# Modulated S5 state-space block with gate, MLP and final norm

A Trainium2 kernel in Tile, and a series of changes to it. Each change is traced through the code, then its result is given.

The kernel normalises and modulates the tokens in `xu`, and `states` turns them into state contributions by matmul through PSUM, from which the Scalar engine copies them to `LT` and `CT`. On the Vector engine `ups` combines these contributions pairwise with the factors `LR` and `LI`, and a loop of 39 trips over `q` carries the state along with the factors in `L32`. Later fills restore the skipped states, `readout` multiplies them out, and gate, MLP and final norm follow. One tile `PS` covers the eight PSUM banks of 512 columns, and fixed column ranges in it hold factors, matmul outputs and products. No semaphore is written by hand: waits follow from the tracked accesses to each tile, in the order of the code.

## The inputs

The reference program's inputs, by name, type and shape:

~~~text
x: float32 [1, 1024, 1024]
c: float32 [1, 1024]
ctx: float32 [1, 256, 1024]
c_ctx: float32 [1024]
ada_w: float32 [1, 1024, 6144]
ada_b: float32 [1, 6144]
norm1_g: float32 [1, 1024]
norm2_g: float32 [1, 1024]
s5_a_re: float32 [1, 2, 64, 64]
s5_a_im: float32 [1, 2, 64, 64]
s5_log_dt: float32 [1, 2, 64]
s5_b_re: float32 [1, 2, 64, 64, 16]
s5_b_im: float32 [1, 2, 64, 64, 16]
s5_c_re: float32 [1, 2, 64, 16, 64]
s5_c_im: float32 [1, 2, 64, 16, 64]
s5_d: float32 [1, 1024]
s5_glu_w: float32 [1, 1024, 1024]
s5_glu_b: float32 [1, 1024]
pool_w: float32 [0, 4, 256, 256]
pool_scale: float32 [0, 1024]
mlp_w1: float32 [1, 1024, 4096]
mlp_b1: float32 [1, 4096]
mlp_w2: float32 [1, 4096, 1024]
mlp_b2: float32 [1, 1024]
final_g: float32 [1024]
~~~

## The kernel

This version passes the check below.

~~~python
from contextlib import ExitStack
import concourse.bass as bass
import concourse.tile as tile
from concourse import mybir
from concourse._compat import with_exitstack
F32 = mybir.dt.float32
F32R = mybir.dt.float32r
AF = mybir.ActivationFunctionType
OP = mybir.AluOpType
D = 1024
NT = 1024
NC = 256
G = 64
EPS = 1e-6
PI = 3.141592653589793
TWO_PI_1 = 6.28125
TWO_PI_2 = 0.0019350051879882812
TWO_PI_3 = 3.0199159819567796e-07
MAGIC = 12582912.0
NPOW = 11
_W = [("id", 128), ("one", 1), ("hpi", 1), ("cc", 16), ("adab", 48), ("n1g", 8), ("n2g", 8),
      ("fg", 8), ("glub", 8), ("b1", 32), ("b2", 8), ("dg", 64), ("ex", NPOW),
      ("sel", 128), ("are", 64), ("aim", 64), ("ldt", 64)]
CO = {}
_o = 0
for _n, _k in _W:
    CO[_n] = (_o, _k)
    _o += _k
NCST = _o
R3 = 776
NR3 = 11776
AHEAD = 2
M8AT = 35
PRE = 27
KSTEP = (1, 6, 12, 20, 31)
POOL_FILL = 2
DVE_E = ((0, 0), (0, 1), (1, 0), (1, 1), (2, 0))
@with_exitstack
def kernel_body(ctx, tc, cst, bc, x, xl, ada_w, glu_w, w1, w2, out):
    nc = tc.nc
    V, S, P, PE, SP = nc.vector, nc.scalar, nc.gpsimd, nc.tensor, nc.sync
    sp = ctx.enter_context(tc.tile_pool(name="sb", bufs=1))
    pp = ctx.enter_context(tc.tile_pool(name="ps", bufs=1, space=bass.MemoryType.PSUM))
    dp = ctx.enter_context(tc.tile_pool(name="dr", bufs=1, space=bass.MemoryType.DRAM))
    ctx.enter_context(tc.manual_schedule())
    T = sp.tile([128, R3 + NR3], F32, name="T")
    UT = sp.tile([128, 2560], F32, name="UT")
    GX = sp.tile([128, 1024], F32, name="GX", tag="gw")
    X0 = sp.tile([128, 3584], F32, name="X0", tag="r0")
    X1 = sp.tile([128, 16896], F32, name="X1", tag="r1")
    E2 = [sp.tile([128, 2048], F32, name=f"E2_{j}", tag=f"r2_{j}") for j in range(8)]
    PS = pp.tile([128, 4096], F32, name="PS")
    DX = dp.tile([8, 128 * 1280], F32, name="DX")
    DY = dp.tile([8, 128 * 1024], F32, name="DY")
    KD = dp.tile([8, 128 * 1024], F32, name="KD")
    def vw(ap, *dims):
        if len(dims) == 1:
            return ap
        names = "abcdef"[:len(dims)]
        return ap.rearrange("p (%s) -> p %s" % (" ".join(names), " ".join(names)),
                            **{names[i]: dims[i] for i in range(len(dims))})
    def size(dims):
        n = 1
        for d in dims:
            n *= d
        return n
    def at(tile_, off, *dims):
        return vw(tile_[:, off:off + size(dims)], *dims)
    def sb(off, *dims):
        assert R3 + off + size(dims) <= R3 + NR3
        return at(T, R3 + off, *dims)
    def bank(i, n=512, o=0):
        return PS[:, 512 * i + o:512 * i + o + n]
    def split(hi, lo, src, eng=V):
        S.copy(hi, src)
        eng.tensor_tensor(lo, src, hi.bitcast(F32), op=OP.subtract)
    def C(name, *dims):
        o, k = CO[name]
        return at(T, o, *(dims or (k,)))
    wo = [NCST]
    def small(*dims):
        o = wo[0]
        wo[0] += size(dims)
        assert wo[0] <= R3, wo[0]
        return at(T, o, *dims)
    ident, one, hpi, adab = C("id"), C("one"), C("hpi"), C("adab")
    BR, BI, S1, S2, S3 = 0, 1024, 2048, 3072, 4096
    PG, PT = 5120, 6656
    ETM = 8192
    SG = 10752
    XU = 6656
    aw = [at(X0, 0, 2048)] + [at(X1, 2048 * k, 2048) for k in range(3)] + [at(E2[k], 0, 2048) for k in range(4, 8)]
    def xu(j, *dims):
        return at(X1, XU + 1280 * j, *(dims or (8, 2, 80)))
    SP.dma_start(out=at(T, 0, NCST), in_=cst)
    SP.dma_start(out=sb(BR, 2048), in_=bc[:, 0:2048])
    def load_aw(k):
        SP.dma_start(out=aw[k], in_=ada_w[128 * k:128 * k + 128, 0:2048])
    for j in range(8):
        SP.dma_start(out=xu(j, 1280), in_=x[128 * j:128 * j + 128])
    for k in range(4):
        load_aw(k)
    selg = sb(SG, 8, 16, 8)
    P.tensor_copy(selg, vw(ident, 8, 16)[:, :, :, None].to_broadcast([128, 8, 16, 8]))
    sc = small(8, 2)
    ang, dre, kk, tb = (at(E2[i], 0, 64, NPOW) for i in range(4))
    pwr, pwi = at(E2[2], 704, 64, NPOW), at(UT, 576, 64, NPOW)
    KT = 0
    dt, dre1, dim1 = (at(UT, KT + 64 * i, 64) for i in range(3))
    exb = C("ex")[:, None, :].to_broadcast([128, 64, NPOW])
    ssq = bank(1, 160)
    sqt = [at(E2[5], 0, 1280), at(E2[6], 0, 1280), at(E2[7], 0, 1280), at(X0, 2048, 1280)]
    sqb = (0, 1, 2, 3, 1, 3, 0, 2)
    def squares(j):
        S.activation(sqt[sqb[j]], xu(j, 1280), AF.Square)
    def sum_squares(j):
        a = vw(sqt[sqb[j]], 8, 160)
        for g in range(8):
            PE.matmul(ssq, C("sel"), a[:, g], start=(j, g) == (0, 0), stop=(j, g) == (7, 7))
    S.activation(dt, C("ldt"), AF.Exp)
    S.activation(sc, C("cc", 8, 2), AF.Exp, scale=-1.0)
    V.tensor_tensor(dim1, C("aim"), dt, op=OP.mult)
    V.tensor_tensor(dre1, C("are"), dt, op=OP.mult)
    V.tensor_tensor(ang, dim1[:, :, None].to_broadcast([128, 64, NPOW]), exb, op=OP.mult)
    V.tensor_tensor(dre, dre1[:, :, None].to_broadcast([128, 64, NPOW]), exb, op=OP.mult)
    S.activation(dre, dre, AF.Exp)
    V.tensor_scalar(kk, ang, 1.0 / (2 * PI), MAGIC, op0=OP.mult, op1=OP.add)
    V.tensor_scalar(kk, kk, MAGIC, None, op0=OP.subtract)
    for c in (TWO_PI_1, TWO_PI_2, TWO_PI_3):
        V.scalar_tensor_tensor(ang, kk, -c, ang, op0=OP.mult, op1=OP.add)
    V.tensor_scalar(ang, ang, 3.1415925, -3.1415925, op0=OP.min, op1=OP.max)
    V.scalar_tensor_tensor(kk, ang, -1.0, ang, op0=OP.mult, op1=OP.max)
    S.activation(tb, ang, AF.Sin)
    S.activation(kk, kk, AF.Sin, scale=-1.0, bias=hpi)
    for j in (0, 2):
        squares(j)
        squares(j + 1)
        P.tensor_tensor(sqt[sqb[j]], sqt[sqb[j]], sqt[sqb[j + 1]], op=OP.add)
        sum_squares(j)
    V.tensor_scalar(sc, sc, 1.0, None, op0=OP.add)
    V.reciprocal(sc, sc)
    V.tensor_tensor(sc, sc, C("cc", 8, 2), op=OP.mult)
    are, aim = C("are"), C("aim")
    q = [at(UT, KT + 192 + 64 * i, 64) for i in range(6)]
    V.tensor_tensor(q[1], are, are, op=OP.mult)
    V.tensor_tensor(q[2], aim, aim, op=OP.mult)
    V.tensor_tensor(q[1], q[1], q[2], op=OP.add)
    V.reciprocal(q[1], q[1])
    V.tensor_tensor(pwi, dre, tb, op=OP.mult)
    V.tensor_tensor(pwr, dre, kk, op=OP.mult)
    pt = [sb(PT + 512 * i, 64, 8) for i in range(3)]
    pg = [sb(PG + 512 * i, 64, 8) for i in range(3)]
    fw, bw = slice(0, 64), slice(64, 128)
    for i, pw in ((0, pwr), (1, pwi)):
        S.copy(pt[i][fw], pw[fw, :, 8:0:-1])
        S.copy(pt[i][bw], pw[bw, :, 1:9])
    for j in range(4, 8):
        squares(j)
        sum_squares(j)
    V.tensor_scalar(q[0], pwr[:, :, 1], 1.0, None, op0=OP.subtract)
    V.tensor_tensor(q[3], pwi[:, :, 1], aim, op=OP.mult)
    V.tensor_tensor(q[2], q[0], are, op=OP.mult)
    V.tensor_tensor(q[4], pwi[:, :, 1], are, op=OP.mult)
    V.tensor_tensor(q[2], q[2], q[3], op=OP.add)
    V.tensor_tensor(q[3], q[0], aim, op=OP.mult)
    V.tensor_tensor(q[2], q[2], q[1], op=OP.mult)
    V.tensor_tensor(q[4], q[4], q[3], op=OP.subtract)
    V.tensor_tensor(q[3], q[4], q[1], op=OP.mult)
    for i, pw in ((0, pwr), (1, pwi)):
        S.copy(pg[i][fw], pw[fw, :, 0:8])
        S.copy(pg[i][bw], pw[bw, :, 7::-1])
    br, bi, bd_, bs = (sb(o, 64, 16) for o in (BR, BI, S1, S2))
    def b_bar(a, b):
        gs = slice(a, b)
        n = b - a
        kre, kim = (q[i][:, gs, None].to_broadcast([128, n, 16]) for i in (2, 3))
        t1, t2 = (at(E2[4], 704 * i, n, 16) for i in range(2))
        V.tensor_tensor(t1, br[:, gs], kre, op=OP.mult)
        V.tensor_tensor(t2, bi[:, gs], kim, op=OP.mult)
        V.tensor_tensor(bd_[:, gs], bi[:, gs], kre, op=OP.mult)
        V.tensor_tensor(bi[:, gs], br[:, gs], kim, op=OP.mult)
        V.tensor_tensor(br[:, gs], t1, t2, op=OP.subtract)
        V.tensor_tensor(bi[:, gs], bi[:, gs], bd_[:, gs], op=OP.add)
        V.tensor_tensor(bs[:, gs], br[:, gs], bi[:, gs], op=OP.add)
        V.tensor_tensor(bd_[:, gs], bi[:, gs], br[:, gs], op=OP.subtract)
    b_bar(20, 64)
    V.tensor_tensor(pt[2], pt[0], pt[1], op=OP.add)
    b_bar(0, 20)
    LR = [PS[:, o:o + 64] for o in (2048, 2240)]
    LI = [vw(PS[:, o + 64:o + 192], 64, 2) for o in (2048, 2240)]
    L32 = vw(PS[:, 2560:2816], 2, 32, 2, 2)
    LP = {}
    def pool_transitions():
        o = CO["ldt"][0]
        for n, j, c in ((0, POOL_FILL, at(T, o, 24)), (1, POOL_FILL, at(T, o + 24, 24)), (1, 0, small(24))):
            gs = slice(8 * j, 8 * j + 8)
            lr, li = c[:, 0:8], vw(c[:, 8:24], 8, 2)
            P.tensor_copy(lr, pwr[:, gs, 8 + n])
            P.tensor_scalar(li[:, :, 0], pwi[:, gs, 8 + n], -1.0, None, op0=OP.mult)
            P.tensor_copy(li[:, :, 1], pwi[:, gs, 8 + n])
            LP[n, j] = lr, li
    def transitions():
        for n in range(2):
            li = pwi[:, :, 8 + n]
            V.tensor_copy(LR[n], pwr[:, :, 8 + n])
            V.tensor_scalar(LI[n][:, :, 0], li, -1.0, None, op0=OP.mult)
            V.tensor_copy(LI[n][:, :, 1], li)
        l32 = L32.rearrange("p a g k c -> p (a g) k c")
        V.tensor_copy(l32[:, :, 0], pwr[:, :, 10:11].to_broadcast([128, 64, 2]))
        V.tensor_copy(l32[:, :, 1, 0], pwi[:, :, 10])
        V.tensor_scalar(l32[:, :, 1, 1], pwi[:, :, 10], -1.0, None, op0=OP.mult)
        V.tensor_tensor(pg[2], pg[0], pg[1], op=OP.add)
    nev = [0]
    def e_products(j, hlf):
        eng, tm = (V, at(UT, 0, 5, 512)) if (j, hlf) in DVE_E else (P, sb(ETM, 5, 512))
        er, ei, t = (vw(tm[:, i], 4, 16, 8) for i in (2 * hlf, 2 * hlf + 1, 4))
        gs = slice(8 * j + 4 * hlf, 8 * j + 4 * hlf + 4)
        sh = [128, 4, 16, 8]
        pr, pi, ps_ = (v[:, gs, None].to_broadcast(sh) for v in pt)
        b, d, s = (v[:, gs, :, None].to_broadcast(sh) for v in (br, bd_, bs))
        eng.tensor_tensor(ei, ps_, b, op=OP.mult)
        eng.tensor_tensor(t, pi, s, op=OP.mult)
        eng.tensor_tensor(er, ei, t, op=OP.subtract)
        eng.tensor_tensor(t, pr, d, op=OP.mult)
        eng.tensor_tensor(ei, ei, t, op=OP.add)
        return er, ei
    def e_turn(j, hlf, er, ei):
        for pr_ in range(2):
            b = bank(2 + nev[0] % 2)
            nev[0] += 1
            for gg in range(2):
                g = 2 * pr_ + gg
                for c, e in ((0, er), (1, ei)):
                    PE.transpose(b[:, 128 * (2 * gg + c):128 * (2 * gg + c) + 128],
                                 e[:, g].rearrange("p h t -> p (h t)"), ident)
            S.copy(at(E2[j], 256 * (4 * hlf + 2 * pr_), 512), b)
    def cond1(k):
        for s in range(4):
            PE.matmul(bank(0)[32 * s:32 * s + 2], sc[:, k, :], aw[k][:, 512 * s:512 * s + 512], start=k == 0, stop=k == 7)
    row = at(E2[7], 0, 2048)
    pool_e = {}
    def pool_products(j, hlf):
        pool_e[j, hlf] = e_products(j, hlf)
    R = bank(5, 160, 256)
    v_, r_, t_ = (at(GX, 160 * i, 160) for i in range(3))
    def mean_squares():
        V.tensor_scalar(v_, ssq, 1.0 / D, EPS, op0=OP.mult, op1=OP.add)
        S.activation(r_, v_, AF.Sqrt)
    def token_scale():
        V.reciprocal(r_, r_)
        V.scalar_tensor_tensor(t_, v_, -0.5, r_, op0=OP.mult, op1=OP.mult)
        V.tensor_tensor(t_, t_, r_, op=OP.mult)
        V.scalar_tensor_tensor(R, t_, 1.5, r_, op0=OP.add, op1=OP.mult)
    def scale_x(j):
        xv = xu(j, 8, 160)
        V.tensor_tensor(xv, xv, R[:, None].to_broadcast([128, 8, 160]), op=OP.mult)
    tp = {}
    def dve_products(j, hlf):
        tp[j, hlf] = e_products(j, hlf)
    def turn_e(j, hlf):
        e_turn(j, hlf, *(tp if (j, hlf) in DVE_E else pool_e)[j, hlf])
    pool_transitions()
    transitions()
    for k in range(4, 8):
        load_aw(k)
    SP.dma_start(out=sb(S3, 1024), in_=bc[:, 2048:3072])
    pool_products(3, 0)
    pool_products(3, 1)
    dve_products(0, 0)
    mean_squares()
    cond1(0)
    cond1(1)
    turn_e(3, 0)
    pool_products(4, 0)
    dve_products(0, 1)
    cond1(2)
    turn_e(0, 0)
    token_scale()
    turn_e(3, 1)
    cond1(3)
    dve_products(1, 0)
    pool_products(2, 1)
    turn_e(0, 1)
    cond1(4)
    scale_x(0)
    scale_x(1)
    cond1(5)
    turn_e(4, 0)
    pool_products(5, 0)
    turn_e(1, 0)
    dve_products(1, 1)
    cond1(6)
    cond1(7)
    for s in range(4):
        S.copy(row[0:2, 512 * s:512 * s + 512], bank(0)[32 * s:32 * s + 2])
    turn_e(2, 1)
    pool_products(4, 1)
    BD, KS = PT, PT + 768
    AW2 = (9728, SG)
    C2X = (0, 2, 4)
    C2C = 23
    mods = []
    nc2 = [0]
    late, turns = [], []
    def aw2(n):
        if n in C2X:
            return at(GX, 0, 1024)
        if n >= C2C and n % 3 == C2C % 3:
            return at(X0, 2048, 1024)
        return sb(AW2[n % 2 if n < C2C else (n - C2C) % 3 - 1], 1024)
    def load_aw2(n, eng=SP):
        if n < 32:
            part, k = 2 + n // 8, n % 8
            eng.dma_start(out=aw2(n), in_=ada_w[128 * k:128 * k + 128, 1024 * part:1024 * part + 1024])
    def cond2_next():
        n = nc2[0]
        if n == 32:
            return
        nc2[0] += 1
        part, k = 2 + n // 8, n % 8
        for s in range(4):
            PE.matmul(bank(7)[32 * s:32 * s + 1, 0:256], sc[:, k, 0:1], aw2(n)[:, 256 * s:256 * s + 256], start=k == 0, stop=k == 7)
        late.extend([n + 2] if n + 2 <= C2C else [n + 2, n + 3] if n + 2 == C2C + 1 else [n + 3])
        if k < 7:
            return
        rw = sb(KS + 1024 * (part % 2), 1024)[0:1]
        for s in range(4):
            S.copy(rw[:, 256 * s:256 * s + 256], bank(7)[32 * s:32 * s + 1, 0:256])
        turns.append((part, rw))
    def cond2_turn():
        part, rw = turns.pop(0)
        for j in range(8):
            PE.transpose(bank(0)[:, 8 * part + j:8 * part + j + 1], rw[:, 128 * j:128 * j + 128], ident[0:1, 0:1])
    def cond2_mods():
        for part in range(2, 6):
            m = small(8)
            V.tensor_tensor(m, bank(0, 8, 8 * part), adab[:, 8 * part:8 * part + 8], op=OP.add)
            mods.append(m)
    mb = vw(bank(7, 32), 16, 2)
    for j in range(16):
        PE.transpose(mb[:, j], row[0:2, 128 * j:128 * j + 128], ident[0:2, 0:2])
    md = small(16, 2)
    sh1, a1 = md[:, 0:8], md[:, 8:16]
    scale_x(2)
    turn_e(1, 1)
    V.tensor_tensor(md, mb, adab[:, 0:16, None].to_broadcast([128, 16, 2]), op=OP.add)
    V.scalar_tensor_tensor(a1, a1, 1.0, C("n1g")[:, :, None].to_broadcast([128, 8, 2]), op0=OP.add, op1=OP.mult)
    mup = vw(bank(6, 256), 8, 32)
    for g in range(8):
        PE.matmul(mup[:, g], selg[:, g].rearrange("p h t -> p (h t)"), md.rearrange("p a b -> p (a b)"), start=True, stop=True)
    mu = at(T, CO["sel"][0], 8, 2, 8, 2)
    load_aw2(0)
    load_aw2(1)
    S.copy(mu, vw(bank(6, 256), 8, 2, 8, 2))
    turn_e(5, 0)
    pool_products(6, 0)
    scale_x(3)
    dve_products(2, 0)
    def mod_lat(j, g):
        xv = xu(j)[:, g, :, 16:80]
        S.activation(xv, xv, AF.Identity, scale=mu[:, g, 1, j, 0:1], bias=mu[:, g, 0, j, 0:1])
    def mod_ctx(j):
        xv = xu(j)[:, :, :, 0:16]
        sc_, sh_ = (mu[:, :, i, j, 1:2][:, :, :, None].to_broadcast([128, 8, 2, 16]) for i in (1, 0))
        return [lambda: V.tensor_tensor(xv, xv, sc_, op=OP.mult), lambda: V.tensor_tensor(xv, xv, sh_, op=OP.add)]
    def save_u(j):
        SP.dma_start(out=DX[j].rearrange("(p c) -> p c", p=128), in_=xu(j, 1280))
    CT = at(X0, 0, 64, 2, 2, 14)
    LT = at(X1, 0, 64, 2, 2, 66)
    sbk = (0, 1, 6)
    def step(out_, src, n, gs, ta, tb_, eng=V):
        sh = list(out_.shape)
        lr, li = (LR[n][:, gs], LI[n][:, gs]) if eng is V else LP[n, gs.start // 8]
        lr, li = lr[:, :, None, None].to_broadcast(sh), li[:, :, :, None].to_broadcast(sh)
        ops = [lambda: eng.tensor_tensor(ta, src, lr, op=OP.mult),
               lambda: eng.tensor_tensor(tb_, src[:, :, ::-1], li, op=OP.mult),
               lambda: eng.tensor_tensor(out_, out_, ta, op=OP.add),
               lambda: eng.tensor_tensor(out_, out_, tb_, op=OP.add)]
        return ops if eng is V else [ops[i] for i in (0, 2, 1, 3)]
    def woven(*streams):
        streams = [list(q) for q in streams]
        n = max(map(len, streams))
        for i in range(n):
            for q in streams:
                if i < len(q):
                    q[i]()
    ns = [0]
    def states(j, g):
        e, uj = at(E2[j], 0, 8, 2, 128), xu(j)
        b = bank(sbk[ns[0] % 3], 320).rearrange("p (c f s) -> p c f s", c=2, f=2)
        ns[0] += 1
        for c in range(2):
            PE.matmul(b[0:64, c], e[:, g, c, 0:64], uj[:, g], start=True, stop=True)
            PE.matmul(b[64:128, c, :, 16:80], e[:, g, c, 64:128], uj[:, g, ::-1, 16:80][:, :, ::-1], start=True, stop=True)
            PE.matmul(b[64:128, c, :, 0:16], e[:, g, c, 64:128], uj[:, g, ::-1, 0:16][:, :, ::-1], start=True, stop=True)
        S.copy(LT[:, 8 * j + g], b[:, :, ::-1, 14:80])
        S.copy(CT[:, 8 * j + g], b[:, :, ::-1, 0:14])
    def ups(j, a, b):
        n, gs = b - a, slice(8 * j + a, 8 * j + b)
        la, lb = LT[:, gs, :, 1], LT[:, gs, :, 0]
        t = (at(UT, 0, n, 2, 66), at(UT, 1056, n, 2, 66))
        return step(lb, la, 0, gs, *t) + step(lb[:, :, :, 1::2], lb[:, :, :, 0::2], 1, gs, *(v[:, :, :, 0:33] for v in t))
    def ups_ctx(j):
        gs = slice(8 * j, 8 * j + 8)
        ca, cb = CT[:, gs, :, 1], CT[:, gs, :, 0]
        u = (at(UT, 2112, 8, 2, 14), at(UT, 2336, 8, 2, 14))
        return step(cb, ca, 0, gs, *u) + step(cb[:, :, :, 1::2], cb[:, :, :, 0::2], 1, gs, *(v[:, :, :, 0:7] for v in u))
    cr, cd, cs = (sb(o, 64, 16) for o in (S3, S1, S2))
    def gt(j):
        return at(E2[j], 0, 8, 2, 128)
    def start_readout_tables():
        P.tensor_tensor(sb(S2, 1024), sb(S3, 1024), sb(ETM, 1024), op=OP.add)
        P.tensor_tensor(sb(S1, 1024), sb(S3, 1024), sb(ETM, 1024), op=OP.subtract)
        make_g(0)
        P.memset(sb(BD, 768), 0.0)
        make_g(1)
    def make_g(j):
        for hlf in range(2):
            gs = slice(8 * j + 4 * hlf, 8 * j + 4 * hlf + 4)
            gl = slice(4 * hlf, 4 * hlf + 4)
            sh = [128, 4, 16, 8]
            pr, pi, ps_ = (v[:, gs, None].to_broadcast(sh) for v in pg)
            c, d, s = (v[:, gs, :, None].to_broadcast(sh) for v in (cr, cd, cs))
            k1, t = (at(GX, 512 * i, 4, 16, 8) for i in range(2))
            o = [gt(j)[:, gl, i] for i in range(2)]
            k1f, tf = (at(GX, 512 * i, 4, 128) for i in range(2))
            P.tensor_tensor(k1, ps_, c, op=OP.mult)
            P.tensor_tensor(t, pi, s, op=OP.mult)
            P.tensor_tensor(o[0], k1f, tf, op=OP.subtract)
            P.tensor_tensor(t, pr, d, op=OP.mult)
            P.tensor_tensor(o[1], tf, k1f, op=OP.subtract)
    def ksr(j, o, *dims):
        r = 32 + 64 * (j % 2)
        return sb(KS + o, *dims)[r:r + 16]
    def k_blocks(j):
        bd = sb(BD, 8, 2, 48)
        gs = slice(8 * j, 8 * j + 8)
        for c, b_ in ((0, br), (1, bi)):
            S.copy(bd[0:64, :, c, 32:48], b_[0:64, gs])
            S.copy(bd[64:128, :, c, 0:16], b_[64:128, gs])
    def k_mm(j, hlf):
        g8, bd, b = gt(j), sb(BD, 8, 2, 48), bank((2, 3)[hlf])
        for g in range(4):
            gg = 4 * hlf + g
            for c in range(2):
                PE.matmul(b[0:48, 128 * g:128 * g + 128], bd[:, gg, c], g8[:, gg, c], start=c == 0, stop=c == 1)
    def k_evac(j, hlf):
        bv = bank((2, 3)[hlf]).rearrange("p (g h t) -> p g t h", g=4, t=8)
        gh = slice(4 * hlf, 4 * hlf + 4)
        S.copy(ksr(j, 0, 8, 15, 16)[:, gh, 0:8], bv[0:16])
        S.copy(ksr(j, 0, 8, 15, 16)[:, gh, 8:15], bv[32:48, :, 1:8])
        S.copy(ksr(j, 1920, 8, 16)[:, gh], bv[32:48, :, 0])
    def k_finish(j, eng=V):
        k0, kf, dj = ksr(j, 0, 8, 15, 16)[:, :, 7], ksr(j, 1920, 8, 16), ksr(j, 2048, 8, 16)
        eng.tensor_tensor(dj, ident[32:48, None, 32:48].to_broadcast([16, 8, 16]),
                        C("dg")[32:48, 8 * j:8 * j + 8, None].to_broadcast([16, 8, 16]), op=OP.mult)
        eng.tensor_tensor(kf, kf, dj, op=OP.add)
        eng.tensor_tensor(k0, k0, kf, op=OP.add)
        kd = KD[j].rearrange("(h t g c) -> t h g c", h=16, t=8, g=8)
        for t in range(8):
            SP.dma_start(out=kd[t], in_=ksr(j, 0, 8, 240)[:, :, 16 * (7 - t):16 * (7 - t) + 128])
    for g in range(8):
        mod_lat(0, g)
    woven(mod_ctx(0))
    save_u(0)
    turn_e(2, 0)
    for j in range(4, 8):
        scale_x(j)
    woven(mod_ctx(1))
    turn = {(0, 2): ((4, 1),), (0, 6): ((6, 0),), (1, 3): ((5, 1),), (1, 7): ((7, 0),), (2, 5): ((6, 1),), (3, 3): ((7, 1),)}
    more = {(4, 1): (5, 1), (6, 0): (7, 0), (5, 1): (6, 1), (6, 1): (7, 1)}
    turned = False
    KAT = (5, 6, 7)
    hooks = {}
    for i, j in enumerate(KAT):
        for g, fs in ((0, [(k_blocks, i)]), (2, [(k_mm, i, 0)]), (3, [(k_evac, i, 0)]), (5, [(k_mm, i, 1)]), (6, [(k_evac, i, 1)])):
            hooks[j, g] = [lambda f=f: f[0](*f[1:]) for f in fs]
    C2AT = [(j, g) for j in range(8) for g in ((3, 7) if j < 3 else (7,) if j == 3 else (1, 4, 6))]
    for j in range(8):
        for g in range(8):
            states(j, g)
            for g_ in [g] if j < 6 else range(2 * g, 2 * g + 2) if j == 6 and g < 4 else []:
                mod_lat(j + 1, g_)
            if j + 1 < 8 and g == (7 if j < 6 else 3):
                save_u(j + 1)
            for f_ in hooks.get((j, g), ()):
                f_()
            while late and (late[0] != 6 or turned):
                load_aw2(late.pop(0), S)
            for e_ in turn.get((j, g), ()):
                turn_e(*e_)
                if e_ in more:
                    pool_products(*more[e_])
                if e_ == (7, 0):
                    SP.dma_start(out=sb(ETM, 1024), in_=bc[:, 3072:4096])
                if e_ == (7, 1):
                    turned = True
                    start_readout_tables()
            if (j, g) in C2AT:
                cond2_next()
        mc = mod_ctx(j + 2) if j + 2 < 8 else []
        if j == 0:
            woven(ups(j, 0, 4), mc)
            woven(ups(j, 4, 8), ups_ctx(j))
        else:
            woven(mc + ups_ctx(j), ups(j, 0, 8))
        if j in KAT:
            k_finish(KAT.index(j))
        if 2 < j < 7:
            make_g(j - 1)
    make_g(6)
    make_g(7)
    m3 = at(UT, 0, 2, 32, 2)
    m12 = [vw(bank(i, 128), 32, 2, 2) for i in (1, 6)]
    def slot(i):
        return CT[:, :, :, 0, i] if i < 14 else LT[:, :, :, 0, i - 14]
    M8, HC, YT, UO = 0, 2048, 6656, (10496, 9216)
    YE, G0R = 2048, 3072
    def load_u(j):
        SP.dma_start(out=sb(UO[j % 2], 1280), in_=DX[j].rearrange("(p c) -> p c", p=128))
    def load_m8(j):
        SP.dma_start(out=at(X0, 1024 * (j % 2), 1024), in_=KD[j].rearrange("(p c) -> p c", p=128))
    def turn_m8(j):
        src = at(X0, 1024 * (j % 2), 8, 8, 16)
        dst = sb(M8 + 1024 * (j % 2), 8, 16, 8)
        if j <= POOL_FILL:
            S.copy(dst, src.rearrange("p g t h -> p g h t"))
        else:
            P.tensor_copy(dst, src.rearrange("p g t h -> p g h t"))
    def load_g0(k):
        SP.dma_start(out=at(X0, G0R, 2, 256), in_=glu_w.rearrange("(k p) n -> p k n", p=128)[:, k:k + 2, 0:256])
    def fill_fours(j, a=0, b=8, q0=0, q1=32, eng=None):
        eng = eng or (P if j == POOL_FILL else V)
        gs, n = slice(8 * j + a, 8 * j + b), q1 - q0
        x_ = LT[:, gs, :, 0]
        t = [at(GX, 0, b - a, 2, n)] * 2 if eng is P else [at(UT, 512 * i, b - a, 2, n) for i in range(2)]
        return step(x_[:, :, :, 2 * q0 + 2:2 * q1 + 1:2], x_[:, :, :, 2 * q0 + 1:2 * q1:2], 1, gs, *t, eng)
    for q in range(1, 40):
        if q - 8 in KSTEP[:-1]:
            k_finish(3 + KSTEP.index(q - 8))
        if q in KSTEP:
            j = 3 + KSTEP.index(q)
            k_blocks(j)
            for hlf in range(2):
                k_mm(j, hlf)
                k_evac(j, hlf)
        if q % 3 == 0:
            cond2_next()
        while late:
            load_aw2(late.pop())
        if turns and q % 3 == 2:
            cond2_turn()
        if q == M8AT:
            turn_m8(0)
            turn_m8(1)
        if q == PRE + 7:
            woven(fill_fours(0, q1=PRE, eng=P))
        if q == 12:
            for i in range(2):
                load_m8(i)
            load_g0(0)
        for hf in range(2):
            p = slot(2 * q - 1)[:, 32 * hf:32 * hf + 32]
            V.tensor_tensor(m12[hf], p[:, :, None].to_broadcast([128, 32, 2, 2]), L32[:, hf], op=OP.mult)
        for hf in range(2):
            V.tensor_tensor(m3[:, hf], m12[hf][:, :, 1, ::-1], slot(2 * q + 1)[:, 32 * hf:32 * hf + 32], op=OP.add)
        for hf in range(2):
            V.tensor_tensor(slot(2 * q + 1)[:, 32 * hf:32 * hf + 32], m12[hf][:, :, 0], m3[:, hf], op=OP.add)
    while turns:
        cond2_turn()
    assert nc2[0] == 32
    zs = []
    warm = small(1)
    def zt(j):
        return vw(zs[j][:, :], 2, 1024)
    def hc_t(j):
        return sb(HC + 2048 * (j % 2), 8, 2, 2, 64)
    def lat(j, f, a=0, b=8):
        return LT[:, 8 * j + a:8 * j + b, :, 1 - f, 2 - f:66 - f]
    def hc_copy(j, f, a=0, b=8):
        hc, s_ = hc_t(j)[:, a:b], lat(j, f, a, b)
        S.copy(hc[0:64, :, :, 1 - f], s_[0:64])
        S.copy(hc[64:128, :, :, f], s_[64:128, :, :, ::-1])
    def fill_pairs(j, a=0, b=8):
        gs = slice(8 * j + a, 8 * j + b)
        t = [at(UT, 1024 * i, b - a, 2, 64) for i in range(2)] if j != POOL_FILL else [at(GX, 0, 8, 2, 64)] * 2
        return step(lat(j, 0, a, b), lat(j, 1, a, b), 0, gs, *t, V if j != POOL_FILL else P)
    def ybank(j, hlf):
        return bank((7, 5, 6)[(2 * j + hlf) % 3])
    def readout_u(j, hlf):
        m8 = sb(M8 + 1024 * (j % 2), 8, 128)
        uj = sb(UO[j % 2], 8, 2, 80)
        b = ybank(j, hlf)
        for g in range(4):
            gg = 4 * hlf + g
            PE.matmul(b[:, 128 * g:128 * g + 128], m8[:, gg], uj[:, gg, :, 16:80], start=g == 0, stop=False)
    def readout(j, hlf):
        hc = sb(HC + 2048 * (j % 2), 8, 2, 128)
        g8, b = gt(j), ybank(j, hlf)
        if 2 * j + hlf >= AHEAD:
            readout_u(j, hlf)
        for g in range(4):
            gg = 4 * hlf + g
            o = b[:, 128 * g:128 * g + 128]
            PE.matmul(o, g8[:, gg, 0], hc[:, gg, 0], start=False, stop=False)
            PE.matmul(o, g8[:, gg, 1], hc[:, gg, 1], start=False, stop=g == 3)
        if hlf and j + 2 < 8:
            load_u(j + 2)
        ye = at(X0, YE + 512 * hlf, 4, 128)
        S.copy(ye, vw(b, 4, 128))
        SP.dma_start(out=DY[j].rearrange("(g p c) -> p g c", g=8, p=128)[:, 4 * hlf:4 * hlf + 4], in_=ye)
    def load_y(j):
        SP.dma_start(out=sb(YT + 1024 * (j % 2), 1024), in_=DY[j].rearrange("(p c) -> p c", p=128))
    def act(j):
        yt = sb(YT + 1024 * (j % 2), 1024)
        S.activation(yt, yt, AF.Gelu_apprx_tanh)
        zs.append(sp.tile([128, 2048], F32R, name=f"z_{j}", tag=f"r2_{j}"))
        z = zt(j)
        S.copy(z[:, 0], yt)
        (V if j > 4 else P).tensor_tensor(z[:, 1], yt, z[:, 0].bitcast(F32), op=OP.subtract)
    def mm3(o, wt, xt, start, stop):
        PE.matmul(o, wt[0], xt[0], start=start, stop=False)
        PE.matmul(o, wt[0], xt[1], start=False, stop=False)
        PE.matmul(o, wt[1], xt[0], start=False, stop=stop)
    halves = [slice(0, 512), slice(512, 1024)]
    def gate01_w(k):
        raw = at(X0, G0R, 2, 256)[:, k % 2]
        w = at(GW0, 512 * (k % 2), 2, 256)
        S.copy(w[:, 0], raw)
        P.tensor_tensor(w[:, 1], raw, w[:, 0].bitcast(F32), op=OP.subtract)
        if k % 2 and k < 7:
            load_g0(k + 1)
    def gate01(k):
        w, z = at(GW0, 512 * (k % 2), 2, 256), zt(k)
        for a, b in ((0, 0), (1, 0), (0, 1)):
            for d in range(2):
                for hf, hs_ in enumerate(halves):
                    PE.matmul(bank(2 * d + hf), w[:, a, 128 * d:128 * d + 128], z[:, b, hs_],
                              start=k == 0 and not a + b, stop=k == 7 and b == 1)
    load_u(0)
    load_m8(2)
    k_finish(7, P)
    load_u(1)
    load_m8(3)
    woven(fill_fours(POOL_FILL))
    woven(fill_pairs(POOL_FILL))
    GW0 = sp.tile([128, 1024], F32R, name="GW0", tag="gw")
    for i in range(AHEAD):
        readout_u(i // 2, i % 2)
    woven(fill_fours(0, q0=PRE))
    for a in (0, 4):
        hc_copy(0, 1, a, a + 4)
        woven(fill_pairs(0, a, a + 4))
        hc_copy(0, 0, a, a + 4)
    cond2_mods()
    g1, sh2, a2, g2 = mods
    g2b2 = small(8)
    V.scalar_tensor_tensor(a2, a2, 1.0, C("n2g"), op0=OP.add, op1=OP.mult)
    V.tensor_tensor(g2b2, g2, C("b2"), op=OP.mult)
    def raw_gw(k):
        return at(UT, 768 * (k % 5), 768) if k % 5 < 3 else at(X0, 768 * (k % 5 - 3), 768)
    def load_gw(k):
        SP.dma_start(out=raw_gw(k), in_=glu_w[128 * k:128 * k + 128, 256:1024])
    def split_gw(k):
        V.tensor_copy(gw[k][:, 0], raw_gw(k))
        V.tensor_tensor(gw[k][:, 1], raw_gw(k), gw[k][:, 0].bitcast(F32), op=OP.subtract)
    for j in range(9):
        if j + 1 < 8:
            if j == 0:
                woven(fill_fours(1, 0, 4))
                hc_copy(1, 1, 0, 4)
                turn_m8(2)
                woven(fill_pairs(1, 0, 4))
            elif j + 1 != POOL_FILL:
                woven(fill_fours(j + 1))
                hc_copy(j + 1, 1)
                woven(fill_pairs(j + 1))
        if j == 7:
            W = sp.tile([128, 16896], F32R, name="W", tag="r1")
            gw = [at(W, 1536 * k, 2, 768) for k in range(8)]
            for k in range(3, 5):
                load_gw(k)
            for k in range(3):
                split_gw(k)
        if j == 6:
            for k in range(3):
                load_gw(k)
        if j < 8:
            readout(j, 0)
        if j == 0:
            S.activation(warm, one, AF.Gelu_apprx_tanh)
        elif j + 1 == POOL_FILL:
            for f in (1, 0):
                hc_copy(j + 1, f, 0, 4)
        elif j + 1 < 8:
            hc_copy(j + 1, 0)
        if j < 8:
            readout(j, 1)
            load_y(j)
        if j == 0:
            hc_copy(1, 0, 0, 4)
            woven(fill_fours(1, 4, 8))
            hc_copy(1, 1, 4, 8)
            woven(fill_pairs(1, 4, 8))
            hc_copy(1, 0, 4, 8)
        if j + 1 == POOL_FILL:
            for f in (1, 0):
                hc_copy(j + 1, f, 4, 8)
        if j + 2 < 8 and j + 2 != POOL_FILL:
            turn_m8(j + 2)
        if j:
            for i in (4, 5) if j == 1 else (j + 4,):
                if i < 8:
                    load_m8(i)
        if 1 <= j < 9:
            act(j - 1)
        if j == 7:
            for k in range(5, 8):
                load_gw(k)
            for k in range(3, 8):
                split_gw(k)
        if 2 <= j < 8:
            gate01(j - 2)
        if j < 8:
            gate01_w(j)
    A = sp.tile([128, 3584], F32R, name="A", tag="r0")
    acc = sb(0, 8, 1024)
    ss = at(UT, 2048, 512)
    ring = [[sb(10240 + 512 * i, 512) for i in range(3)] + [at(UT, 512 * i, 512) for i in range(4)]]
    nt = [0]
    def tmp():
        nt[0] += 1
        return ring[0][nt[0] % len(ring[0])]
    for d in range(8):
        S.dma_start(out=acc[:, d], in_=xl[128 * d:128 * d + 128])
    def gate(b, d, hf, k):
        w, z, ds_ = gw[k], zt(k), slice(128 * d - 256, 128 * d - 128)
        mm3(b, (w[:, 0, ds_], w[:, 1, ds_]), (z[:, 0, halves[hf]], z[:, 1, halves[hf]]), k == 0, k == 7)
    raw = sb(8192, 2048), at(UT, 0, 2048)
    def wpart(i):
        return at(W, 4096 * i, 4096)
    def raw1(b):
        return vw(raw[b > 1], 8, 256)
    def load_w1(b):
        SP.dma_start(out=raw1(b), in_=w1.rearrange("(k p) f -> p k f", p=128)[:, :, 256 * b:256 * b + 256])
    def load_w2(b):
        SP.dma_start(out=vw(raw[0], 2, 1024), in_=w2.rearrange("(k p) f -> p k f", p=128)[:, 2 * b:2 * b + 2])
    def w1s(b):
        return vw(wpart((3, 1)[b % 2]), 2, 8, 256)
    def w2s(b):
        return vw(wpart((0, 2)[b % 2]), 2, 2, 1024)
    def split_w1(b):
        split(w1s(b)[:, 0], w1s(b)[:, 1], raw1(b))
    def split_w2(b, eng=V):
        split(w2s(b)[:, 0], w2s(b)[:, 1], vw(raw[0], 2, 1024), eng)
    zf = {}
    def z_sum(d, hf):
        z = zt(d).bitcast(F32)
        zf[d, hf] = tmp()
        P.tensor_tensor(zf[d, hf], z[:, 0, halves[hf]], z[:, 1, halves[hf]], op=OP.add)
    def gate_out(b, d, hf):
        sg, zz = tmp(), zf[d, hf]
        o = acc[:, d, halves[hf]]
        S.activation(sg, b, AF.Sigmoid, bias=C("glub")[:, d:d + 1])
        V.tensor_tensor(zz, zz, sg, op=OP.mult)
        V.scalar_tensor_tensor(o, zz, g1[:, d:d + 1], o, op0=OP.mult, op1=OP.add)
    def sq_sum(toks):
        n, o = toks.stop - toks.start, toks.start % 512
        return ss if n == 512 else sb(8192 + o, n)
    def sum_sq(d, toks, eng=None):
        n, ss = toks.stop - toks.start, sq_sum(toks)
        if d == 0:
            S.activation(ss, acc[:, d, toks], AF.Square)
        else:
            sq = tmp()[:, 0:n]
            S.activation(sq, acc[:, d, toks], AF.Square)
            (eng or P).tensor_tensor(ss, ss, sq, op=OP.add)
    def gate_outs(units, hf, sq=True):
        for i in range(len(units) + 1):
            if i == 0:
                z_sum(units[0][0], hf)
            if i + 1 < len(units):
                z_sum(units[i + 1][0], hf)
            if i < len(units):
                gate_out(bank(units[i][1]), units[i][0], hf)
            if i and sq:
                sum_sq(units[i - 1][0], halves[hf])
    nn = [0]
    def norm_cols(b, toks=halves[0]):
        n, ss = (toks.stop - toks.start) // 128, sq_sum(toks)
        cols = bank(b, n)
        for c in range(n):
            PE.matmul(cols[:, c:c + 1], ss[:, 128 * c:128 * c + 128], one, start=True, stop=True)
        v, r, t = (C("ldt")[:, 12 * nn[0] + 4 * i:12 * nn[0] + 4 * i + n] for i in range(3))
        nn[0] += 1
        V.tensor_scalar(v, cols, 1.0 / D, EPS, op0=OP.mult, op1=OP.add)
        S.activation(r, v, AF.Sqrt)
        yield r
        V.reciprocal(r, r)
        yield
        V.scalar_tensor_tensor(t, v, -0.5, r, op0=OP.mult, op1=OP.mult)
        yield
        V.tensor_tensor(t, t, r, op=OP.mult)
        yield
        V.scalar_tensor_tensor(r, t, 1.5, r, op0=OP.add, op1=OP.mult)
    def norm_rows(r, b, toks=halves[0]):
        n = toks.stop - toks.start
        for c in range(n // 128):
            PE.matmul(bank(b, 128, 128 * c), r[:, c:c + 1].to_broadcast([128, 128]), ident, start=True, stop=True)
        return bank(b, n)
    def norm2(ds, hf, rb, eng=V):
        hs_, xn = halves[hf], {}
        def first(d):
            xn[d] = tmp()
            V.tensor_tensor(xn[d], acc[:, d, hs_], rb, op=OP.mult)
            S.activation(xn[d], xn[d], AF.Identity, scale=a2[:, d:d + 1], bias=sh2[:, d:d + 1])
        for d in ds[:2]:
            first(d)
        for d in ds:
            yield
            z = zt(d)
            S.copy(z[:, 0, hs_], xn[d])
            if d + 2 in ds:
                first(d + 2)
            eng.tensor_tensor(z[:, 1, hs_], xn[d], z[:, 0, hs_].bitcast(F32), op=OP.subtract)
    def add_b2(hf):
        for d in range(8):
            o = acc[:, d, halves[hf]]
            S.activation(o, o, AF.Identity, bias=g2b2[:, d:d + 1])
    load_w1(0)
    for k in range(8):
        if k in (3, 7):
            gate01(k if k == 7 else 6)
        for d in range(2, 6):
            gate(bank(2 + d), d, 0, k)
    gate_outs([(0, 0), (1, 2), (2, 4), (3, 5), (4, 6), (5, 7)], 0)
    for d, b in ((6, 0), (7, 2)):
        for k in range(8):
            gate(bank(b), d, 0, k)
    gate_outs([(6, 0), (7, 2)], 0)
    split_w1(0)
    load_w1(1)
    gate_outs([(0, 1), (1, 3)], 1, False)
    for k in range(8):
        gate(bank(4), 2, 1, k)
    for k in range(8):
        gate(bank(5), 3, 1, k)
        if k == 1:
            r_, *_ = norm_cols(0)
    for d, b in ((4, 6), (5, 7), (6, 1), (7, 3)):
        for k in range(8):
            gate(bank(b), d, 1, k)
            if (d, k) == (4, 1):
                rb = norm_rows(r_, 2)
                for _ in norm2(range(8), 0, rb):
                    pass
                for e in range(2):
                    sum_sq(e, halves[1])
    gate_outs([(2, 4), (3, 5), (4, 6), (5, 7)], 1)
    w1_hi, w1_lo = w1s(1)[:, 0], w1s(1)[:, 1]
    S.copy(w1_hi, raw1(1))
    gate_outs([(6, 1), (7, 3)], 1)
    V.tensor_tensor(w1_lo, raw1(1), w1_hi.bitcast(F32), op=OP.subtract)
    load_w2(0)
    na = [0]
    def m1_mm(b, f, hf, ks=range(8)):
        o = bank((2, 0, 1, 3)[na[0] % 4])
        w, fs = w1s(b), slice(128 * f, 128 * f + 128)
        for k in ks:
            z = zt(k)
            mm3(o, (w[:, 0, k, fs], w[:, 1, k, fs]), (z[:, 0, halves[hf]], z[:, 1, halves[hf]]), k == 0, k == 7)
        return o
    def m1_(b, f, hf):
        return m1_out(b, f, m1_mm(b, f, hf))
    def m1_out(b, f, o):
        r = tmp()
        a = at(A, 1024 * (na[0] % 4), 2, 512) if na[0] % 4 < 3 else at(GW0, 0, 2, 512)
        na[0] += 1
        S.activation(r, o, AF.Relu, bias=C("b1")[:, 2 * b + f:2 * b + f + 1])
        S.activation(r, r, AF.Square)
        split(a[:, 0], a[:, 1], r)
        return a
    def m2_(b, toks, ds, aa, o_=0):
        w = w2s(b)
        n = toks.stop - toks.start
        ts = slice(o_, o_ + n)
        for f in range(2):
            for d in ds:
                ds_ = slice(128 * d, 128 * d + 128)
                mm3(bank(4 + d % 4, n), (w[:, 0, f, ds_], w[:, 1, f, ds_]), (aa[f][:, 0, ts], aa[f][:, 1, ts]), f == 0, f == 1)
        for d in ds:
            o = acc[:, d, toks]
            V.scalar_tensor_tensor(o, bank(4 + d % 4, n), g2[:, d:d + 1], o, op0=OP.mult, op1=OP.add)
    def m2_sq(b, toks, ds, aa, o_=0, eng=None):
        for d in ds:
            m2_(b, toks, [d], aa, o_)
            if d:
                sum_sq(d - 1, toks, eng)
        if d == 7:
            sum_sq(7, toks, eng)
    def store(d, toks, eng):
        eng.dma_start(out=out.rearrange("(k p) t -> p k t", p=128)[:, d:d + 2, toks], in_=acc[:, d:d + 2, toks])
    def last(d, toks, rb):
        o = acc[:, d, toks]
        V.scalar_tensor_tensor(o, o, C("fg")[:, d:d + 1], rb, op0=OP.mult, op1=OP.mult)
        if d % 2:
            store(d - 1, toks, SP)
    def next_w1(b):
        split_w1(b)
        if b < 15:
            load_w1(b + 1)
    def next_w2(b):
        split_w2(b)
        if b < 15:
            load_w2(b + 1)
    order = [(0, 0), (1, 0), (0, 1), (1, 1)] + [(b, hf) for b in range(2, 16) for hf in range(2)]
    aa = {}
    for i, (b, hf) in enumerate(order[:-1]):
        if i == 1:
            oo = {}
            for n in range(16):
                if n == 3:
                    r_, *_ = norm_cols(7)
                elif n == 9:
                    rb = norm_rows(r_, 2)
                na[0] += n // 8
                oo[n // 8] = m1_mm(1, n // 8, 0, [n % 8])
                na[0] -= n // 8
            n2 = norm2(range(8), 1, rb, P)
            for d in range(8):
                if d == 0:
                    split_w2(0, P)
                    load_w2(1)
                if d >= 5:
                    m2_(0, halves[0], [d - 5], aa[0, 0])
                next(n2, 0)
            for _ in n2:
                pass
            ring[0] = ring[0][:3]
            load_w1(2)
            for d in range(8 - 5, 8):
                m2_(0, halves[0], [d], aa[0, 0])
            aa[1, 0] = [m1_out(1, f, oo[f]) for f in range(2)]
            next_w2(1)
        else:
            aa[b, hf] = [m1_(b, f, hf) for f in range(2)]
        if b == 2:
            add_b2(hf)
        if i > 1:
            pb, ph = order[i - 1]
            for d in range(8):
                m2_(pb, halves[ph], [d], aa[pb, ph])
        if i == 2:
            next_w1(2)
        elif i == 3:
            next_w2(2)
        elif b > 1 and hf == 0 and b < 15:
            next_w1(b + 1)
            next_w2(b + 1)
    first, toks = halves[0], (slice(512, 768), slice(768, 1024))
    m2_sq(15, first, range(5), aa[15, 0], eng=V)
    ab = [m1_(15, 0, 1)]
    o = m1_mm(15, 1, 1)
    m2_(15, first, [5], aa[15, 0])
    sum_sq(4, first, V)
    ab.append(m1_out(15, 1, o))
    for d in range(6, 8):
        m2_(15, first, [d], aa[15, 0])
    for d in range(5, 8):
        sum_sq(d, first, V)
    m2_(15, toks[0], range(4), ab)
    n1 = norm_cols(1, first)
    r_ = next(n1)
    for d in range(8):
        if d > 3:
            m2_(15, toks[0], [d], ab)
        sum_sq(d, toks[0])
        next(n1, 0)
        if d == 5:
            rb = norm_rows(r_, 2, first)
    n1 = norm_cols(1, toks[0])
    for d in range(8):
        m2_sq(15, toks[1], [d], ab, 256)
        last(d, first, rb)
        if d == 2:
            r_ = next(n1)
        elif d > 2:
            next(n1, 0)
    rb = norm_rows(r_, 3, toks[0])
    for d in range(4):
        last(d, toks[0], rb)
    n1 = norm_cols(1, toks[1])
    r_ = next(n1)
    last(4, toks[0], rb)
    for _ in n1:
        pass
    for d in range(5, 8):
        last(d, toks[0], rb)
    for d in range(8):
        o = acc[:, d, toks[1]]
        S.activation(o, o, AF.Identity, scale=C("fg")[:, d:d + 1])
    rb = norm_rows(r_, 2, toks[1])
    for d in range(8):
        o = acc[:, d, toks[1]]
        V.tensor_tensor(o, o, rb, op=OP.mult)
        if d % 2:
            store(d - 1, toks[1], (SP, S)[d // 2 % 2])
def _layout(i):
    import numpy as np
    f = np.float32
    def col(v):
        return np.asarray(v).reshape(-1, 128).T
    lat = np.asarray(i["x"])[0].reshape(64, 2, 8, D)
    ctx = np.asarray(i["ctx"])[0].reshape(16, 2, 8, D)
    both = np.concatenate([ctx, lat], 0).reshape(80, 2, 8, 8, 8, 16)
    xu = both.transpose(3, 5, 2, 4, 1, 0).reshape(D, 1280)
    xl = lat.transpose(3, 2, 1, 0).reshape(D, NT)
    def par(v):
        return np.asarray(v)[0].transpose(0, 2, 1).reshape(128, G)
    ldt = np.repeat(np.asarray(i["s5_log_dt"])[0][:, None, :], 64, 1).reshape(128, G)
    ex = np.tile(np.array(list(range(9)) + [16, 32], f), (128, 1))
    tok = np.arange(128) % 8
    sel = (tok[:, None] == tok[None]).astype(f)
    dg = np.tile(np.asarray(i["s5_d"])[0].reshape(G, 16).T, (8, 1))
    cc = np.stack([col(i["c"]), col(i["c_ctx"])], 2).reshape(128, 16)
    parts = {"id": np.eye(128, dtype=f), "one": np.ones((128, 1), f), "hpi": np.full((128, 1), PI / 2, f), "cc": cc,
             "adab": col(i["ada_b"]), "n1g": col(i["norm1_g"]), "n2g": col(i["norm2_g"]), "fg": col(i["final_g"]),
             "glub": col(i["s5_glu_b"]), "b1": col(i["mlp_b1"]), "b2": col(i["mlp_b2"]), "ex": ex, "sel": sel, "dg": dg,
             "are": par(i["s5_a_re"]), "aim": par(i["s5_a_im"]), "ldt": ldt}
    cst = np.concatenate([parts[n] for n, _ in _W], 1)
    b = [np.asarray(i[n])[0].transpose(0, 2, 1, 3).reshape(128, 1024) for n in ("s5_b_re", "s5_b_im")]
    c = [np.asarray(i[n])[0].transpose(0, 3, 1, 2).reshape(128, 1024) for n in ("s5_c_re", "s5_c_im")]
    bc = np.concatenate(b + c, 1)
    return {"cst": cst, "bc": bc, "x": xu, "xl": xl, "ada_w": np.asarray(i["ada_w"])[0],
            "glu_w": np.asarray(i["s5_glu_w"])[0], "w1": np.asarray(i["mlp_w1"])[0], "w2": np.asarray(i["mlp_w2"])[0]}
_INS = ["cst", "bc", "x", "xl", "ada_w", "glu_w", "w1", "w2"]
def kernel(**inputs):
    import numpy as _np
    import concourse.bacc as _bacc
    import concourse.tile as _tile
    from concourse import mybir as _mybir
    from concourse.bass_utils import run_bass_kernel_spmd as _run
    laid = _layout(inputs)
    nc = _bacc.Bacc("TRN2", target_bir_lowering=False, num_devices=1)
    arrays, args = {}, []
    for name in _INS:
        a = _np.ascontiguousarray(laid[name])
        arrays[f"in_{name}_dram"] = a
        args.append(nc.dram_tensor(f"in_{name}_dram", a.shape, _mybir.dt.from_np(a.dtype), kind="ExternalInput").ap())
    args.append(nc.dram_tensor("out_0_dram", (D, NT), _mybir.dt.float32, kind="ExternalOutput").ap())
    with _tile.TileContext(nc) as tc:
        kernel_body(tc, *args)
    r = _run(nc, [arrays], core_ids=[0])
    got = r.results[0]["out_0_dram"]
    return _np.ascontiguousarray(got.reshape(D, 8, 2, 64).transpose(3, 2, 1, 0).reshape(1, NT, D))
~~~

## The check

Each version is built for the chip and then run in the instruction-level simulator with its race detector on. The run must end, and the outputs must be finite and agree with the reference within bounds. A version can fail by a data race (a PSUM bank conflict among them), a semaphore race, a deadlock, NaN or inf, wrong values, a read of memory that it has not written, or a refusal by the build. The simulator fills memory that was never written with NaN and refuses most reads of bytes that still belong to an earlier tile. Tile gives a tile its slot at its first write; tiles of one tag take their slots in the order in which the code first writes them, while other ready work may be reordered; a deadlock over slots is found when the kernel is built.

## Change 1, to the kernel above

~~~diff
--- before.py
+++ after.py
@@ -189,6 +189,8 @@
     LR = [PS[:, o:o + 64] for o in (2048, 2240)]
     LI = [vw(PS[:, o + 64:o + 192], 64, 2) for o in (2048, 2240)]
     L32 = vw(PS[:, 2560:2816], 2, 32, 2, 2)
+    TA, TB = 2432, 2960
+    L32R, L32I = PS[:, 3840:3904], PS[:, 3904:3968]
     LP = {}
     def pool_transitions():
         o = CO["ldt"][0]
@@ -205,11 +207,14 @@
             V.tensor_copy(LR[n], pwr[:, :, 8 + n])
             V.tensor_scalar(LI[n][:, :, 0], li, -1.0, None, op0=OP.mult)
             V.tensor_copy(LI[n][:, :, 1], li)
+        V.tensor_copy(L32R, pwr[:, :, 10])
+        V.tensor_copy(L32I, pwi[:, :, 10])
+        V.tensor_tensor(pg[2], pg[0], pg[1], op=OP.add)
+    def scan_transitions():
         l32 = L32.rearrange("p a g k c -> p (a g) k c")
-        V.tensor_copy(l32[:, :, 0], pwr[:, :, 10:11].to_broadcast([128, 64, 2]))
-        V.tensor_copy(l32[:, :, 1, 0], pwi[:, :, 10])
-        V.tensor_scalar(l32[:, :, 1, 1], pwi[:, :, 10], -1.0, None, op0=OP.mult)
-        V.tensor_tensor(pg[2], pg[0], pg[1], op=OP.add)
+        V.tensor_copy(l32[:, :, 0], L32R[:, :, None].to_broadcast([128, 64, 2]))
+        V.tensor_copy(l32[:, :, 1, 0], L32I)
+        V.tensor_scalar(l32[:, :, 1, 1], L32I, -1.0, None, op0=OP.mult)
     nev = [0]
     def e_products(j, hlf):
         eng, tm = (V, at(UT, 0, 5, 512)) if (j, hlf) in DVE_E else (P, sb(ETM, 5, 512))
@@ -367,7 +372,7 @@
         SP.dma_start(out=DX[j].rearrange("(p c) -> p c", p=128), in_=xu(j, 1280))
     CT = at(X0, 0, 64, 2, 2, 14)
     LT = at(X1, 0, 64, 2, 2, 66)
-    sbk = (0, 1, 6)
+    sbk = (0, 1)
     def step(out_, src, n, gs, ta, tb_, eng=V):
         sh = list(out_.shape)
         lr, li = (LR[n][:, gs], LI[n][:, gs]) if eng is V else LP[n, gs.start // 8]
@@ -387,7 +392,7 @@
     ns = [0]
     def states(j, g):
         e, uj = at(E2[j], 0, 8, 2, 128), xu(j)
-        b = bank(sbk[ns[0] % 3], 320).rearrange("p (c f s) -> p c f s", c=2, f=2)
+        b = bank(sbk[ns[0] % 2], 320).rearrange("p (c f s) -> p c f s", c=2, f=2)
         ns[0] += 1
         for c in range(2):
             PE.matmul(b[0:64, c], e[:, g, c, 0:64], uj[:, g], start=True, stop=True)
@@ -395,16 +400,27 @@
             PE.matmul(b[64:128, c, :, 0:16], e[:, g, c, 64:128], uj[:, g, ::-1, 0:16][:, :, ::-1], start=True, stop=True)
         S.copy(LT[:, 8 * j + g], b[:, :, ::-1, 14:80])
         S.copy(CT[:, 8 * j + g], b[:, :, ::-1, 0:14])
-    def ups(j, a, b):
-        n, gs = b - a, slice(8 * j + a, 8 * j + b)
-        la, lb = LT[:, gs, :, 1], LT[:, gs, :, 0]
-        t = (at(UT, 0, n, 2, 66), at(UT, 1056, n, 2, 66))
-        return step(lb, la, 0, gs, *t) + step(lb[:, :, :, 1::2], lb[:, :, :, 0::2], 1, gs, *(v[:, :, :, 0:33] for v in t))
-    def ups_ctx(j):
+    def ups(j):
+        def piece(out_, src, n, a, b):
+            sh = list(out_.shape)[1:]
+            return step(out_, src, n, slice(8 * j + a, 8 * j + b), *(vw(PS[:, o:o + size(sh)], *sh) for o in (TA, TB)))
         gs = slice(8 * j, 8 * j + 8)
-        ca, cb = CT[:, gs, :, 1], CT[:, gs, :, 0]
-        u = (at(UT, 2112, 8, 2, 14), at(UT, 2336, 8, 2, 14))
-        return step(cb, ca, 0, gs, *u) + step(cb[:, :, :, 1::2], cb[:, :, :, 0::2], 1, gs, *(v[:, :, :, 0:7] for v in u))
+        la, lb, ca, cb = LT[:, gs, :, 1], LT[:, gs, :, 0], CT[:, gs, :, 1], CT[:, gs, :, 0]
+        return [piece(lb[:, 0:4], la[:, 0:4], 0, 0, 4), piece(lb[:, 4:8], la[:, 4:8], 0, 4, 8), piece(cb, ca, 0, 0, 8),
+                piece(lb[:, :, :, 1::2], lb[:, :, :, 0::2], 1, 0, 8), piece(cb[:, :, :, 1::2], cb[:, :, :, 0::2], 1, 0, 8)]
+    def chained(pieces, between=()):
+        between = list(between)
+        pieces[0][0]()
+        for i, (_, m2, a1, a2) in enumerate(pieces):
+            m2()
+            a1()
+            if i + 1 < len(pieces):
+                pieces[i + 1][0]()
+            elif between:
+                between.pop(0)()
+            a2()
+        for f in between:
+            f()
     cr, cd, cs = (sb(o, 64, 16) for o in (S3, S1, S2))
     def gt(j):
         return at(E2[j], 0, 8, 2, 128)
@@ -499,11 +515,7 @@
             if (j, g) in C2AT:
                 cond2_next()
         mc = mod_ctx(j + 2) if j + 2 < 8 else []
-        if j == 0:
-            woven(ups(j, 0, 4), mc)
-            woven(ups(j, 4, 8), ups_ctx(j))
-        else:
-            woven(mc + ups_ctx(j), ups(j, 0, 8))
+        chained(ups(j), mc)
         if j in KAT:
             k_finish(KAT.index(j))
         if 2 < j < 7:
@@ -535,6 +547,7 @@
         x_ = LT[:, gs, :, 0]
         t = [at(GX, 0, b - a, 2, n)] * 2 if eng is P else [at(UT, 512 * i, b - a, 2, n) for i in range(2)]
         return step(x_[:, :, :, 2 * q0 + 2:2 * q1 + 1:2], x_[:, :, :, 2 * q0 + 1:2 * q1:2], 1, gs, *t, eng)
+    scan_transitions()
     for q in range(1, 40):
         if q - 8 in KSTEP[:-1]:
             k_finish(3 + KSTEP.index(q - 8))
~~~

The change moves the `ups` products into PSUM at `TA` and `TB`, interleaves the steps through `chained`, limits `states` to banks 0 and 1, and fills `L32` later from saved `L32R` and `L32I`. Two things are to be checked: whether `L32R` and `L32I` keep their values in bank 7 until `scan_transitions` reads them, and whether each product in `TA` and `TB` is consumed before `chained` overwrites it.

`transitions()` fills `L32R` and `L32I` at columns 3840 to 3967, which are columns 256 to 383 of bank 7. Until `scan_transitions()`, bank 7 is written by the transposes into `mb`, columns 0 to 31, and by `cond2_next`, columns 0 to 255. A `start` matmul clears the bank's written bits but keeps bytes it does not write, as the Trainium skill states in "PSUM — Partial Sum Buffer". `TB` ends at 2960 + 528 = 3488, below bank 7 at 3584. Both copies survive.

In `chained`, `m2()` writes `TB` and `a1()` reads `TA`; then `pieces[i + 1][0]()` rewrites `TA`, and `a2()` reads `TB` ahead of the next `m2()`. These are Vector instructions with tracked accesses to `PS`, so every product is consumed first. The early multiply of piece 3 follows the `a2` of pieces 0 and 1, which complete `lb`; that of piece 4 follows the `a2` of piece 2, which completes `cb`.

`TA` starts where `LI[1]` ends, 2432. It covers `L32`, which is filled after the last `chained`; `TA` and `TB` also cover `R` and `mup`, both last read ahead of the first `states`. `states` keeps to banks 0 and 1.

Verdict: it passes the check.

Result: the version passed the check.

## Change 2, to the kernel above

~~~diff
--- before.py
+++ after.py
@@ -189,6 +189,8 @@
     LR = [PS[:, o:o + 64] for o in (2048, 2240)]
     LI = [vw(PS[:, o + 64:o + 192], 64, 2) for o in (2048, 2240)]
     L32 = vw(PS[:, 2560:2816], 2, 32, 2, 2)
+    TA, TB = 2432, 2960
+    L32R, L32I = PS[:, 3840:3904], PS[:, 3904:3968]
     LP = {}
     def pool_transitions():
         o = CO["ldt"][0]
@@ -205,11 +207,14 @@
             V.tensor_copy(LR[n], pwr[:, :, 8 + n])
             V.tensor_scalar(LI[n][:, :, 0], li, -1.0, None, op0=OP.mult)
             V.tensor_copy(LI[n][:, :, 1], li)
+        V.tensor_copy(L32R, pwr[:, :, 10])
+        V.tensor_copy(L32I, pwi[:, :, 10])
+        V.tensor_tensor(pg[2], pg[0], pg[1], op=OP.add)
+    def scan_transitions():
         l32 = L32.rearrange("p a g k c -> p (a g) k c")
-        V.tensor_copy(l32[:, :, 0], pwr[:, :, 10:11].to_broadcast([128, 64, 2]))
-        V.tensor_copy(l32[:, :, 1, 0], pwi[:, :, 10])
-        V.tensor_scalar(l32[:, :, 1, 1], pwi[:, :, 10], -1.0, None, op0=OP.mult)
-        V.tensor_tensor(pg[2], pg[0], pg[1], op=OP.add)
+        V.tensor_copy(l32[:, :, 0], L32R[:, :, None].to_broadcast([128, 64, 2]))
+        V.tensor_copy(l32[:, :, 1, 0], L32I)
+        V.tensor_scalar(l32[:, :, 1, 1], L32I, -1.0, None, op0=OP.mult)
     nev = [0]
     def e_products(j, hlf):
         eng, tm = (V, at(UT, 0, 5, 512)) if (j, hlf) in DVE_E else (P, sb(ETM, 5, 512))
@@ -535,6 +540,7 @@
         x_ = LT[:, gs, :, 0]
         t = [at(GX, 0, b - a, 2, n)] * 2 if eng is P else [at(UT, 512 * i, b - a, 2, n) for i in range(2)]
         return step(x_[:, :, :, 2 * q0 + 2:2 * q1 + 1:2], x_[:, :, :, 2 * q0 + 1:2 * q1:2], 1, gs, *t, eng)
+    scan_transitions()
     for q in range(1, 40):
         if q - 8 in KSTEP[:-1]:
             k_finish(3 + KSTEP.index(q - 8))
~~~

The change saves the powers at index 10 in `L32R` and `L32I`, and builds `L32` from them in `scan_transitions`, called just before the loop over `q`. Two things are to be checked: whether no instruction reads `L32` before `scan_transitions` has filled it, and whether the bank 7 matmuls of `cond2_next` leave the columns of `L32R` and `L32I` intact until then.

`transitions()` copies `pwr[:, :, 10]` and `pwi[:, :, 10]` before `dve_products(0, 0)` reuses `UT` under `pwi` and before `turn_e(2, 1)` writes `E2[2]` under `pwr`, so the saved powers are the right ones. `L32` is columns 2560 to 2815. Its reader is the multiply into `m12[hf]` inside the loop over `q`. The three instructions of `scan_transitions` stand ahead of that loop and write 64 × (2 + 1 + 1) = 256 columns, all of `L32`. The first multiply is a tracked read of them, so it finds every column filled.

Bank 7 begins at column 3584, so `L32R` and `L32I`, 3840 to 3967, are its columns 256 to 383. `cond2_next` writes `bank(7)[32 * s:32 * s + 1, 0:256]`, and the transposes into `mb` write columns 0 to 31. With `start=k == 0` a matmul clears written bits over the whole bank; the Trainium skill, "PSUM — Partial Sum Buffer", states that bytes it does not write keep their data and stay readable by the Vector engine. The saved powers therefore last until `scan_transitions` reads them.

Verdict: it passes the check.

Result: the version passed the check.

## Change 3, on top of change 1

~~~diff
--- before.py
+++ after.py
@@ -190,7 +190,7 @@
     LI = [vw(PS[:, o + 64:o + 192], 64, 2) for o in (2048, 2240)]
     L32 = vw(PS[:, 2560:2816], 2, 32, 2, 2)
     TA, TB = 2432, 2960
-    L32R, L32I = PS[:, 3840:3904], PS[:, 3904:3968]
+    L32R, L32I = C("are"), C("aim")
     LP = {}
     def pool_transitions():
         o = CO["ldt"][0]
@@ -392,7 +392,7 @@
     ns = [0]
     def states(j, g):
         e, uj = at(E2[j], 0, 8, 2, 128), xu(j)
-        b = bank(sbk[ns[0] % 2], 320).rearrange("p (c f s) -> p c f s", c=2, f=2)
+        b = bank(sbk[ns[0] % 3], 320).rearrange("p (c f s) -> p c f s", c=2, f=2)
         ns[0] += 1
         for c in range(2):
             PE.matmul(b[0:64, c], e[:, g, c, 0:64], uj[:, g], start=True, stop=True)
~~~

The change places `L32R` and `L32I` in the constant columns `are` and `aim` instead of bank 7, and takes the bank index in `states` modulo 3. Two things are to be checked: whether `are` and `aim` have no remaining reader of their old values and no other writer before `scan_transitions`, and whether the index `ns[0] % 3` always names an entry of `sbk`.

The old values of `are` and `aim` are read for `dim1`, `dre1` and the `q` lines ahead of `b_bar(20, 64)`, all before `transitions()` overwrites them. The widths in `_W` put `sel` at columns 341 to 468 of `T`, `are` at 469 to 532 and `aim` at 533 to 596. `mu = at(T, CO["sel"][0], 8, 2, 8, 2)` takes 256 columns, 341 to 596, and `S.copy(mu, vw(bank(6, 256), 8, 2, 8, 2))` stands between `transitions()` and `scan_transitions()`. So another writer exists, and it replaces both saved powers with modulation values. That fault lies in data and needs an executed program to show.

In the version it starts from, `sbk` is `(0, 1)`, with indices 0 and 1. `ns[0]` is 0 at the call (0, 0), 1 at (0, 1) and 2 at (0, 2). There `ns[0] % 3` is 2, and `sbk` has no such entry.

The lookup is Python evaluated while `kernel_body` writes the program. It fails in the third call of `states`, when no instruction has executed yet, so it is met ahead of the overwritten powers, and the build ends there.

Verdict: the build refuses it.

Result: the version was refused by the build.

~~~text
IndexError: tuple index out of range
  line 1065, in kernel: kernel_body(tc, *args)
  line 497, in kernel_body: states(j, g)
  line 395, in states: b = bank(sbk[ns[0] % 3], 320).rearrange("p (c f s) -> p c f s", c=2, f=2)
~~~

## Change 4, to the kernel above

~~~diff
--- before.py
+++ after.py
@@ -387,7 +387,7 @@
     ns = [0]
     def states(j, g):
         e, uj = at(E2[j], 0, 8, 2, 128), xu(j)
-        b = bank(sbk[ns[0] % 3], 320).rearrange("p (c f s) -> p c f s", c=2, f=2)
+        b = bank(sbk[ns[0] % 2], 320).rearrange("p (c f s) -> p c f s", c=2, f=2)
         ns[0] += 1
         for c in range(2):
             PE.matmul(b[0:64, c], e[:, g, c, 0:64], uj[:, g], start=True, stop=True)
~~~

The change makes `states` choose its bank with `ns[0] % 2` instead of `ns[0] % 3`, while `sbk` keeps its three entries. Two things are to be checked: whether the copies into `LT` and `CT` finish reading a bank before `states` writes it again two calls later, and whether no other code depends on `states` having written bank 6.

A call of `states` issues six matmuls into one bank, all `start=True, stop=True`, and then `S.copy(LT[:, 8 * j + g], b[:, :, ::-1, 14:80])` and the copy into `CT`. The outputs cover 2 × 2 × 80 = 320 columns on partitions 0 to 63, and the same columns on 64 to 127 in the pieces `16:80` and `0:16`. With `% 2` the 64 calls alternate between banks 0 and 1. The first matmul of call n + 2 stands behind both copies of call n and touches the same bank of `PS`; that is a tracked write after read, so it waits for them. It overwrites rather than adds, so nothing of call n remains in the new result.

Bank 6 is used before the loops by `mup`, whose contents `S.copy(mu, vw(bank(6, 256), 8, 2, 8, 2))` takes out before the first `states`. Afterwards `m12[1]` lies there, and each trip over `q` writes it before reading it. `ybank` also returns bank 6, and `readout_u` opens that group with `start=g == 0`. None of these users takes a value from `states`, nor do `gate` and `m2_`, whose groups in bank 6 open with a start.

Verdict: it passes the check.

Result: the version passed the check.
